# A change to a kernel

A Trainium2 kernel in raw Bass for eight cores. Each change is traced through the code before it is run; then its result is given, and at the end why.

## The inputs

From the reference program:

~~~python
D_MODEL = 1024
BATCH = 8
SEQ = 4096
DEPTH = 1
HEAD_DIM = 64
A_HEADS = 8
A_WIDTH = A_HEADS * HEAD_DIM
CHUNK = 128
B_HEADS = 8
B_KV_GROUPS = 2
B_HPG = B_HEADS // B_KV_GROUPS
B_WIDTH = B_HEADS * HEAD_DIM
KV_WIDTH = B_KV_GROUPS * HEAD_DIM
CMP_LEN = 32
CMP_STRIDE = 16
CMP_HIDDEN = 256
SEL_BLOCK = 64
SEL_TOPK = 16
WINDOW = 512
Q_BLOCK = 128
N_BUCKETS = 32
MAX_DISTANCE = 128
D_FF = 2816
MIX_WIDTH = A_WIDTH + B_WIDTH
SPLIT_WIDTHS = (2 * A_WIDTH, B_WIDTH, KV_WIDTH, KV_WIDTH, KV_WIDTH, KV_WIDTH, KV_WIDTH, KV_WIDTH, 3 * B_HEADS)
IN_COLS = sum(SPLIT_WIDTHS)
SPLIT_OFFSETS = tuple(int(v) for v in np.cumsum(SPLIT_WIDTHS)[:-1])
EPS = 1e-6
NEG = -1e30
FORCE = 1e6
SCALE = HEAD_DIM ** -0.5
def setup_inputs(seed: int = 0) -> dict:
    key = jax.random.key(seed)
    ks = jax.random.split(key, 32)
    nrm = lambda k, shape, s: jax.random.normal(k, shape, jnp.float32) * s
    gain = lambda k, shape: 1.0 + 0.05 * jax.random.normal(k, shape, jnp.float32)
    L = DEPTH
    return {
        "x": nrm(ks[0], (BATCH, SEQ, D_MODEL), 1.0),
        "ffn1_norm_g": gain(ks[1], (L, D_MODEL)),
        "ffn1_w_gate": nrm(ks[2], (L, D_MODEL, D_FF), D_MODEL ** -0.5),
        "ffn1_w_up": nrm(ks[3], (L, D_MODEL, D_FF), D_MODEL ** -0.5),
        "ffn1_w_down": nrm(ks[4], (L, D_FF, D_MODEL), D_FF ** -0.5),
        "mix_norm_g": gain(ks[5], (L, D_MODEL)),
        "w_in": nrm(ks[6], (L, D_MODEL, IN_COLS), D_MODEL ** -0.5),
        "gmlp_v_norm_g": gain(ks[7], (L, A_WIDTH)),
        "gmlp_w_s": nrm(ks[8], (L, A_HEADS, CHUNK, CHUNK), 0.5 * CHUNK ** -0.5),
        "gmlp_b_s": gain(ks[9], (L, A_HEADS, CHUNK)),
        "q_norm_g": gain(ks[10], (L, HEAD_DIM)),
        "k_norm_g": gain(ks[11], (L, 3, HEAD_DIM)),
        "cmp_pe": nrm(ks[12], (L, 2, CMP_LEN, HEAD_DIM), 0.1),
        "cmp_w1": nrm(ks[13], (L, 2, CMP_LEN * HEAD_DIM, CMP_HIDDEN), (CMP_LEN * HEAD_DIM) ** -0.5),
        "cmp_b1": nrm(ks[14], (L, 2, CMP_HIDDEN), 0.02),
        "cmp_w2": nrm(ks[15], (L, 2, CMP_HIDDEN, HEAD_DIM), CMP_HIDDEN ** -0.5),
        "cmp_b2": nrm(ks[16], (L, 2, HEAD_DIM), 0.02),
        "rel_bias": nrm(ks[17], (B_HEADS, N_BUCKETS), 0.5),
        "w_out": nrm(ks[18], (L, MIX_WIDTH, D_MODEL), MIX_WIDTH ** -0.5),
        "ffn2_norm_g": gain(ks[19], (L, D_MODEL)),
        "ffn2_w_gate": nrm(ks[20], (L, D_MODEL, D_FF), D_MODEL ** -0.5),
        "ffn2_w_up": nrm(ks[21], (L, D_MODEL, D_FF), D_MODEL ** -0.5),
        "ffn2_w_down": nrm(ks[22], (L, D_FF, D_MODEL), D_FF ** -0.5),
        "final_norm_g": gain(ks[23], (L, D_MODEL)),
    }
~~~

## The kernel

This version passes the check below. Parts that the changes do not touch are left out, as marked.

~~~python
import math
from contextlib import ExitStack
import numpy as np
import concourse.bass as bass
import concourse.mybir as mybir
from concourse.bass_utils import run_bass_kernel_spmd
F32 = mybir.dt.float32
BF16 = mybir.dt.bfloat16
AF = mybir.ActivationFunctionType
ALU = mybir.AluOpType
T = 4096
D = 1024
DFF = 2816
NF = 22
TB = 512
NBLK = T // TB
EPS = 1e-6
BIG = 30000.0
class Ev:
    counting = True
    def __init__(self, sem):
        self.sem = sem
        self.n = 0
        self.val = {}
    def up(self, *key, by=1):
        self.n += by
        if self.counting:
            self.val[key] = self.n
        assert self.val[key] == self.n
        return self.sem, by
    def dma(self, *key):
        return self.up(*key, by=16)
    def at(self, *key):
        return self.sem, 0 if self.counting else self.val[key]
    def all(self):
        return self.sem, 0 if self.counting else max(self.val.values())
class Queue:
    def __init__(self, eng):
        self.e = eng
        self.known = {}
    def wait_ge(self, sem, val):
        if self.known.get(sem.num, 0) < val:
            self.known[sem.num] = val
            self.e.wait_ge(sem, val)
class Count:
    def __getattr__(self, name):
        return lambda *a, **k: self
def _t5_bucket_np(d):
    n = np.maximum(d, 0)
    nf = np.maximum(n, 1).astype(np.float32)
    large = 16 + (np.log(nf / np.float32(16.0)) / np.float32(math.log(8.0)) * np.float32(16.0)).astype(np.int32)
    large = np.minimum(large, 31)
    return np.where(n < 16, n, large)
def _static_consts():
# ... lines 55 to 73 left out
    c["c_selmask"] = m[:, :, 0, :].reshape(8, 4, 128, 64).transpose(0, 2, 1, 3).copy()
    p = np.arange(128)[:, None]
    j = np.arange(128)[None, :]
    c["c_tw4"] = np.where(p > j, 0.0, -8.0 * BIG).astype(np.float32)
    s = np.arange(T)
    c["c_erows"] = (s[None, :] // 64 == np.arange(64)[:, None]).astype(np.float32)
    n = np.arange(256)[:, None]
    jb = np.arange(64)[None, :]
    ov = ((16 * n <= 64 * jb + 63) & (16 * n + 31 >= 64 * jb) & (n < 255)).astype(np.float32)
    one = (np.arange(256) < 255).astype(np.float32)[:, None]
    st = np.concatenate([one, ov[:, 1:]], axis=1)
    c["c_vcf_static"] = st.reshape(2, 128, 64).transpose(1, 0, 2).copy()
# ... lines 86 to 93 left out
    c["c_bd"] = bd
    c["c_tril"] = (np.arange(128)[:, None] <= np.arange(128)[None, :]).astype(np.float32)
    return c
def _prep_weights(inp):
    f = lambda a: np.ascontiguousarray(a, dtype=np.float32)
    w = {}
    for tag, pre in (("1", "ffn1"), ("2", "ffn2")):
        wg = inp[pre + "_w_gate"][0]
        wu = inp[pre + "_w_up"][0]
        wd = inp[pre + "_w_down"][0]
        w["wg" + tag] = f(wg.reshape(8, 128, NF, 128).transpose(2, 1, 0, 3))
        w["wu" + tag] = f(wu.reshape(8, 128, NF, 128).transpose(2, 1, 0, 3))
# ... lines 106 to 136 left out
COMPUTE = (
# ... lines 138 to 144 left out
NW = 10
DMAS = (
    ["csp", "cpl", "cer", "fst", "tabld", "selm", "wtv", "wtr", "ptv", "ptr", "wtvst", "wtrst"]
    + ["xld%d" % k for k in range(3)]
    + ["xlp%d" % k for k in range(3)]
    + ["xst%d" % k for k in range(3)]
    + ["W%d" % k for k in range(NW)]
    + ["pW%d" % k for k in range(NW)]
    + ["Wst%d" % k for k in range(NW)]
)
FFN_IN_X = {b: 2 * b + 2 for b in range(7)}
FFN_IN_X[7] = 13
FFN_IN_Z = {b: 2 * b + 1 for b in range(6)}
FFN_ORDER = [0]
for _b in range(NBLK):
    FFN_ORDER.append(FFN_IN_X[_b])
    if _b in FFN_IN_Z:
        FFN_ORDER.append(FFN_IN_Z[_b])
FFN_ORDER.append(15)
FFN_PLACE = {n: i for i, n in enumerate(FFN_ORDER)}
TM_BEFORE = {0: None, 15: 7}
TM_BEFORE.update({n: b for b, n in FFN_IN_X.items()})
TM_BEFORE.update({n: b + 1 for b, n in FFN_IN_Z.items()})
QK_COLS = [4, 5, 6, 7, 10, 11]
PJ_LAST = 3
def ncmp(b):
    n0 = 32 * b - 1 if b > 0 else 0
    return n0, 32 * b + 30 - n0 + 1
def vcf_tiles(b):
    n0, n = ncmp(b)
    return sorted({n0 // 128, (n0 + n - 1) // 128})
def cmp_tiles(c):
    return [0, 1] if c >= 16 else [0]
def win_tiles(c):
    return [kt for kt in range(c - 4, c + 1) if kt >= 0]
def sel_tiles(c):
    return [kt for kt in (c - 1, c) if kt >= 0] + list(range(0, c - 1))
def norm_steps(ni):
    return [("sq", ni, k) for k in range(8)] + [("ones", ni), ("ln", ni), ("rt", ni)] + [("hn", ni, k) for k in range(8)]
def ffn_groups(n, pre=None, mid=None, post=None):
    G = []
    for f in range(NF):
        for p in range(4):
            G.append((2, [("gate", n, f, p)]))
            if p == 1 and f:
                G[-1][1].append(("act", n, f - 1))
        G[-1][1].append(("th", n, f))
        for p in range(4):
            G.append((2, [("up", n, f, p)]))
            if p == 1:
                G[-1][1].append(("t", n, f))
        if pre is not None:
            if 1 <= f <= 4:
                G[-1][1].extend([("sq", pre, 2 * f - 2), ("sq", pre, 2 * f - 1)])
            if f == 6:
                G.append((8, [("ones", pre), ("ln", pre), ("rt", pre)]))
            if 8 <= f < 16:
                G[-1][1].append(("hn", pre, f - 8))
    G[-1][1].append(("act", n, NF - 1))
    for d in range(8):
        for p in range(11):
            G.append((2, [("dn", n, d, p)]))
            if p == 1 and d:
                G[-1][1].append(("dr", n, d - 1))
            if p == 4 and d and post is not None:
                G[-1][1].append(("sq", post, d - 1))
            if mid is not None and d < 2 and p in (2, 4, 6, 8):
                G[-1][1].append(("sq", mid, 4 * d + p // 2 - 1))
            if mid is not None and d >= 4 and p in (5, 8):
                G[-1][1].append(("hn", mid, 2 * (d - 4) + p // 7))
        if mid is not None and d == 2:
            G.append((8, [("ones", mid), ("ln", mid), ("rt", mid)]))
    G[-1][1].append(("dr", n, 7))
    if post is not None:
        G[-1][1].append(("sq", post, 7))
        G.append((8, [("ones", post), ("ln", post), ("rt", post)]))
        for k in range(4):
            G.append((1, [("hn", post, 2 * k), ("hn", post, 2 * k + 1)]))
    return G
def proj_groups(b):
    G = []
    def pj(j, after):
        for p in range(4):
            G.append((2, [("pj", b, j, p)]))
        G[-1][1].append((after, b, j))
    def cw(kv):
        for pc in range(8):
            G.append((4, [("cw", b, kv, pc)]))
    def hidden(kv, g):
        G.append((0.5, [("hadd", b, kv, g), ("hg", b, kv, g)]))
    def turned(kv, g):
        G.append((0.5, [("htr", b, kv, g), ("hcp", b, kv, g)]))
    def gm(ci):
        G.append((2, [("gmm", b, ci), ("gadd", b, ci)]))
    G.append((0.5, [("vn", b, ci) for ci in range(4)]))
    pj(8, "cs")
    pj(9, "cs")
    cw(0)
    hidden(0, 0)
    pj(0, "u")
    turned(0, 0)
    hidden(0, 1)
    pj(1, "u")
    turned(0, 1)
    pj(2, "u")
    G.append((1, [("kc", b), ("kc32", b), ("kcs", b)]))
    pj(3, "u")
    G.append((1, [("kbd", b), ("kln", b), ("kct", b)]))
    cw(1)
    hidden(1, 0)
    gm(0)
    gm(1)
    turned(1, 0)
    hidden(1, 1)
    gm(2)
    gm(3)
    turned(1, 1)
    G.append((0.5, [("vm", b, 0), ("vc", b, 0)]))
    G.append((0.5, [("vm", b, 1), ("vc", b, 1)]))
    return G
class Tile:
    def __init__(self, c, g, kind, keys, first, last):
        self.c, self.g, self.kind, self.keys, self.first, self.last = c, g, kind, keys, first, last
TILES = []
def attention_groups(b):
    G = []
    waiting = []
    lag = []
    units = [(4 * b + i // 2, i % 2) for i in range(8)]
    def settle(piece=None):
        while waiting and (piece is None or piece in waiting):
            G.append((0, [waiting.pop(0)]))
    def weigh(t):
        tile = TILES[t]
        u = (tile.c, tile.g)
        if tile.first:
            i = units.index(u)
            if i:
                settle(({"c": "p3", "w": "wc", "s": "sw"}[tile.kind],) + units[i - 1])
        G.append((0.4, [("pv", t)]))
        if tile.last:
            waiting.extend({"c": [("p1",) + u, ("p2",) + u, ("p3",) + u], "w": [("wc",) + u], "s": [("sw",) + u]}[tile.kind])
    def tile(*what):
        t = len(TILES)
        TILES.append(Tile(*what))
        G.append((0.6, [("sc", t)]))
        if waiting:
            G[-1][1].append(waiting.pop(0))
        if len(lag) == 2:
            weigh(lag.pop(0))
        G[-1][1].append(("ex", t))
        lag.append(t)
    def compressed_and_window(u):
        c, g = u
        cmps, wins = cmp_tiles(c), win_tiles(c)
        return ([(c, g, "c", nt, i == 0, i == len(cmps) - 1) for i, nt in enumerate(cmps)]
                + [(c, g, "w", kt, i == 0, i == len(wins) - 1) for i, kt in enumerate(wins)])
    def selected(u):
        c, g = u
        sels = sel_tiles(c)
        return [(c, g, "s", kt, i == 0, i == len(sels) - 1) for i, kt in enumerate(sels)]
    def mask(u):
        while any((TILES[t].c, TILES[t].g, TILES[t].kind) == (*u, "c") for t in lag):
            weigh(lag.pop(0))
        settle(("p2",) + u)
        G.append((0.3, [("nst",) + u, ("qm",) + u]))
    ahead = compressed_and_window(units[0])
    for i, u in enumerate(units):
        ahead += compressed_and_window(units[i + 1]) if i < 7 else []
        for what in ahead[:-2]:
            tile(*what)
        mask(u)
        for what in ahead[-2:]:
            tile(*what)
        if i >= 2 and i % 2 == 0:
            settle(("sw",) + units[i - 1])
            G.append((0.5, [("ytr", u[0] - 1), ("yc", u[0] - 1)]))
        sels = selected(u)
        ahead = sels[-2:] if i == 6 else []
        for what in sels[:-2] if i == 6 else sels:
            tile(*what)
    while lag:
        weigh(lag.pop(0))
    settle()
    G.append((0.5, [("ytr", 4 * b + 3), ("yc", 4 * b + 3)]))
    return G
def merged(A, B, end):
    ta, tb = sum(w for w, _ in A), sum(w for w, _ in B)
    out = []
    i = j = ca = cb = 0
    while i < len(A) or j < len(B):
        if j == len(B) or (i < len(A) and ca / ta <= end * cb / tb):
            out += A[i][1]
            ca += A[i][0]
            i += 1
        else:
            out += B[j][1]
            cb += B[j][0]
            j += 1
    return out
def between(b):
    L = []
    n3 = 4 * b + 2
    if b >= 0:
        for d in range(8):
            L += [("om", b, d), ("oa", b, d), ("sq", n3, d)]
    if b == 7:
        return L + norm_steps(n3)[8:]
    for i, j in enumerate(QK_COLS):
        L += [("pj", b + 1, j, p) for p in range(4)] + [("qsq", b + 1, j)]
        if b >= 0 and i == 1:
            L += [("ones", n3), ("ln", n3), ("rt", n3)]
        if i:
            L += [("bd", b + 1, QK_COLS[i - 1]), ("qk", b + 1, QK_COLS[i - 1])]
        if b >= 0 and i >= 2:
            L += [("hn", n3, 2 * i - 4), ("hn", n3, 2 * i - 3)]
    for ci in range(4):
        L += [("pvt", b + 1, ci), ("vg", b + 1, ci)]
        if ci == 0:
            L += [("bd", b + 1, 11), ("qk", b + 1, 11)]
        L += [("pr", b + 1, ci), ("vw", b + 1, ci)]
    return L + [("vrs", b + 1)]
def plan():
    L = norm_steps(0)
    A = ffn_groups(0, mid=4, post=1)
    for h in range(8):
        A[16 + 8 * h][1].append(("tab", h))
    for i in range(24):
        A[96 + 4 * i][1].append(("tabl", i))
    A[240][1].append(("tabs",))
    L += merged(A, [], 1)
    for b in range(-1, NBLK):
        if b >= 0:
            n = FFN_IN_X[b]
            A = ffn_groups(n, pre=4 * b - 1 if 1 <= b <= 6 else None, post=4 * b + 5 if b < 7 else None)
            L += merged(A, attention_groups(b), 0.95)
        L += between(b)
        if b < 7:
            A = ffn_groups(FFN_IN_Z[b], mid=4 * b + 8) if b in FFN_IN_Z else []
            L += merged(A, proj_groups(b + 1), 0.9)
    L += merged(ffn_groups(15, pre=27, post=31), [], 1)
    return L
PLAN = plan()
USES = []
for _s in PLAN:
    if _s[0] in ("gate", "up", "pj") and _s[3] == 0:
        USES.append(_s[0:3])
    elif _s[0] in ("om", "cw"):
        USES.append(_s)
    elif _s[0] == "dn" and _s[3] in (0, 4, 8):
        USES.append(("dn", _s[1], _s[2], _s[3] // 4))
USE_INDEX = {u: i for i, u in enumerate(USES)}
def first_use(u):
    if u[0] in ("gate", "up", "dn"):
        return (u[0], u[1] % 2) + u[2:]
    return (u[0], 0) + u[2:]
def build(shapes):
    nc = bass.Bass("TRN2", target_bir_lowering=False, dynamic_dma_scratch_size=8192)
    es = ExitStack()
    dr = {}
    for nm, shp in shapes.items():
        dr[nm] = nc.dram_tensor(nm, list(shp), F32, kind="ExternalInput").ap()
    outT = nc.dram_tensor("outT", [D, T], F32, kind="ExternalOutput").ap()
    fsc = nc.dram_tensor("fsc", [8, 128, 512], F32)
    scr = {}
    for nm in ("wg1", "wu1", "wd1", "wg2", "wu2", "wd2", "wfm", "wo", "w1", "wtm_v", "wtm_r"):
        scr[nm] = nc.dram_tensor("scr_" + nm, list(shapes[nm]), BF16).ap()
    def sb(name, shape, dt):
        return es.enter_context(nc.sbuf_tensor(name, shape, dt))
    xb = [sb("xb%d" % i, [128, 8, TB], F32) for i in range(3)]
    hF = sb("hF", [128, 8, TB], BF16)
    hP = sb("hP", [128, 8, TB], BF16)
    actT = sb("actT", [128, NF, TB], BF16)
    W = [sb("W%d" % i, [128, 1024], BF16) for i in range(NW)]
    rstd = [sb("rstd%d" % i, [128, 512], F32) for i in range(2)]
    rq = [sb("rq%d" % i, [128, 512], F32) for i in range(2)]
    th = [sb("th%d" % i, [128, 512], F32) for i in range(3)]
    vnb = [sb("vnb%d" % i, [128, 512], BF16) for i in range(4)]
    PT = [sb("PT%d" % i, [128, 512], BF16) for i in range(4)]
    yT = sb("yT", [128, 8, TB], BF16)
    QS = sb("QS", [128, 2, 4, 4, 128], BF16)
    yb = sb("yb", [128, 512], F32)
    ybb = sb("ybb", [128, 512], BF16)
    NS = [sb("NS%d" % g, [128, 128], BF16) for g in range(2)]
    KS = [sb("KS%d" % g, [128, T], BF16) for g in range(2)]
    KW = [sb("KW%d" % g, [128, 2 * TB], BF16) for g in range(2)]
    Vs = sb("Vs", [128, 2, 32, 65], BF16)
    Vw = sb("Vw", [128, 2, 8, 65], BF16)
    csrc = [sb("csrc%d" % kv, [128, 16 + TB], BF16) for kv in range(2)]
    kcT = [sb("kcT%d" % g, [128, 256], BF16) for g in range(2)]
    hidT = sb("hidT", [128, 2, 2, 2, 256], BF16)
    VCF = sb("VCF", [128, 2, 2, 128], BF16)
    TD = [sb("TD%d" % i, [128, 2, 4, 128], BF16) for i in range(2)]
    TS1 = [sb("TS1%d" % i, [128, 2, 4, 128], BF16) for i in range(2)]
    TCn = [sb("TCn%d" % i, [128, 2, 4, 128], BF16) for i in range(2)]
    EW = sb("EW", [128, 256], BF16)
    TW4 = sb("TW4", [128, 128], BF16)
    gates = sb("gates", [128, 4, 24], F32)
    selm = sb("selm", [128, 4, 64], F32)
    ident = sb("ident", [128, 128], BF16)
    bdm = sb("bdm", [128, 128], BF16)
    onesm = sb("onesm", [128, 128], BF16)
    WsT = sb("WsT", [128, 8, 128], BF16)
    bT = sb("bT", [128, 4, 128], F32)
    gvrow = sb("gvrow", [128, 512], F32)
    hbias = sb("hbias", [128, 2, 256], F32)
    b2row = sb("b2row", [128, 64], F32)
    b2col = sb("b2col", [128, 1], F32)
    w2sb = sb("w2sb", [128, 2, 2, 64], BF16)
    pesb = sb("pesb", [64, 2, 32], BF16)
    gnames = ("ffn1_norm_g", "mix_norm_g", "ffn2_norm_g", "final_norm_g")
    gcols = [sb("g_" + nm, [128, 8], F32) for nm in gnames]
    qgc = sb("qgc", [128, 1], F32)
    kgc = sb("kgc", [128, 3], F32)
    small = sb("small", [128, 64], F32)
    vsum = sb("vsum", [128, 8], F32)
    impb = sb("impb", [128, 64], F32)
    impw = sb("impw", [128, 64], F32)
    m8a = sb("m8a", [128, 8], F32)
    m8b = sb("m8b", [128, 8], F32)
    hid32 = sb("hid32", [32, 256], F32)
    hidb = sb("hidb", [32, 256], BF16)
    kc32 = sb("kc32", [128, 32], F32)
    kcsq = sb("kcsq", [128, 32], BF16)
    kcr = sb("kcr", [128, 32], F32)
    vtmp = sb("vtmp", [128, 4, 64], F32)
    psb = [es.enter_context(nc.psum_tensor("psb%d" % i, [128, 512], F32)) for i in range(8)]
    wtv = actT[:, 8:16, :].rearrange("p a t -> p (a t)").rearrange("p (k n) -> p k n", k=8)
    wtr = actT[:, 16:21, :].rearrange("p a t -> p (a t)")[:, 0:8 * 280].rearrange("p (k n) -> p k n", k=8)
    vge = [actT[:, 2 * ci:2 * ci + 2, :].rearrange("p a t -> p (a t)").bitcast(F32) for ci in range(4)]
    ohs = hP[0:33, 0:2, :].rearrange("p a t -> p (a t)").bitcast(F32)
    rbx = hP[0:33, 2, 0:16].bitcast(F32)
    tril = hP[:, 3, 0:256].bitcast(F32)
    wst32 = [hP[:, 4 + 2 * hh:6 + 2 * hh, :].rearrange("p a t -> p (a t)").bitcast(F32).rearrange("p (h t) -> p h t", h=4) for hh in range(2)]
    sqb = PT[0:2]
    stage = [xb[2][:, i, :] for i in range(6)]
    S = {nm: Ev(es.enter_context(nc.semaphore("s_" + nm))) for nm in COMPUTE}
    for nm in DMAS:
        S[nm] = Ev(es.enter_context(nc.semaphore("d_" + nm)))
    def rows_of(src2d, nparts):
        a = src2d.ap
        return bass.AP(src2d.tensor, src2d.offset, [[0, nparts], [a[-1][0], a[-1][1]]])
    def w8(i):
        return W[i % NW][:].rearrange("p (k m) -> p k m", k=8)
    def w4(i):
        return W[i % NW][:].rearrange("p (j n) -> p j n", j=4)
    def is_first(u):
        return u == first_use_at[first_use(u)]
    first_use_at = {}
    for u in USES:
        first_use_at.setdefault(first_use(u), u)
    def landed(u):
        i = USE_INDEX[u]
        return S["%s%d" % ("pW" if is_first(u) else "W", i % NW)].at(i)
    def used(u):
        if u[0] == "dn":
            return S["dmm"].at(*u[1:])
        return S[u[0]].at(*u[1:])
    def weight(u, of):
        i = USE_INDEX[u]
        if u[0] in ("gate", "up"):
            return of["%s%d" % ("wg" if u[0] == "gate" else "wu", 1 + u[1] % 2)][u[2]], w8(i)
        if u[0] == "dn":
            f0, f1 = 8 * u[3], min(8 * u[3] + 8, NF)
            return of["wd%d" % (1 + u[1] % 2)][u[2]][:, f0:f1, :], w8(i)[:, 0:f1 - f0, :]
        if u[0] == "cw":
            return of["w1"][u[2], :, 4 * u[3]:4 * u[3] + 4, :], w4(i)
        return of["wfm" if u[0] == "pj" else "wo"][u[2]], w8(i)
    def x_landed(b):
        return S["%s%d" % ("xld" if b < 3 else "xlp", b % 3)].at(b, 7)
    TABLES = [(TD, 256, 511, 128), (TS1, 384, 511, 128), (TCn, 353, 496, 16)]
    def bias_tables(tile):
        g = tile.g
        if tile.kind == "c":
            near = 128 - 8 * tile.c + 128 * tile.keys
            return [(EW[:, near:near + 128], TCn[i][:, g, :, :]) for i in range(2)] if near >= 0 else []
        return [(ident[:, :], t) for t in key_tables(tile)]
    def key_tables(tile):
        g = tile.g
        if tile.keys == tile.c:
            return [TD[0][:, g, :, :], TD[1][:, g, :, :]]
        if tile.keys == tile.c - 1:
            return [TS1[0][:, g, :, :], TS1[1][:, g, :, :]]
        if tile.kind == "w" and tile.keys == tile.c - 4:
            return [TW4[:, :].unsqueeze(1).to_broadcast([128, 4, 128])]
        return []
    bank_of = {}
    def norm_source(ni):
        return hF if ni % 4 in (0, 2) else hP
    def walk(handlers):
        for s in PLAN:
            if s[0] in handlers:
                handlers[s[0]](*s[1:])
    def tensor_program(q):
        pe = q.e
        tenant = {}
        turn = {"A": 0, "S": 0, "Z": 0, "M": 0}
        rings = {"A": [0, 1, 2], "S": [3, 4], "Z": [3, 4, 5, 6, 7], "M": [3, 4, 5, 6, 7, 0, 1, 2]}
        def claim(use, ring, *let_go):
            if isinstance(ring, int):
                bank = ring
            else:
                bank = rings[ring][turn[ring] % len(rings[ring])]
                turn[ring] += 1
            if bank in tenant:
                q.wait_ge(*S[tenant[bank][0]].at(*tenant[bank][1:]))
            tenant[bank] = let_go
            bank_of[use] = bank
        def tab(h):
            if h == 0:
                q.wait_ge(*S["csp"].all())
                q.wait_ge(*S["memset"].at("rbx"))
            claim(("tab", h), "Z", "tabcp", h)
            pe.matmul(psb[bank_of["tab", h]][:, :], lhsT=rbx[:, h:h + 1].to_broadcast([33, 128]), rhs=ohs,
                      start=True, stop=True).then_inc(*S["tabmm"].up(h))
        def ones(ni):
            claim(("ss", ni), "M" if ni % 4 == 2 else "A", "ln", ni)
            if ni == 0:
                q.wait_ge(*S["memset"].at("ones"))
            for k in range(8):
                q.wait_ge(*S["sq"].at(ni, k))
                mm = pe.matmul(psb[bank_of["ss", ni]][:, :], lhsT=onesm[:, :], rhs=norm_source(ni)[:, k, :], start=k == 0, stop=k == 7)
            mm.then_inc(*S["ssum"].up(ni))
        def gate(n, f, p):
            if p == 0:
                claim(("gate", n, f), "A", "t", n, f)
                q.wait_ge(*landed(("gate", n, f)))
            wt = w8(USE_INDEX["gate", n, f])
            ni = 4 * (n // 2) + 2 * (n % 2)
            for k in (2 * p, 2 * p + 1):
                q.wait_ge(*S["h"].at(ni, k))
                mm = pe.matmul(psb[bank_of["gate", n, f]][:, :], lhsT=wt[:, k, :], rhs=hF[:, k, :], start=k == 0, stop=k == 7)
            if p == 3:
                mm.then_inc(*S["gate"].up(n, f))
        def up(n, f, p):
            if p == 0:
                claim(("up", n, f), "A", "act", n, f)
                q.wait_ge(*landed(("up", n, f)))
            wt = w8(USE_INDEX["up", n, f])
            for k in (2 * p, 2 * p + 1):
                mm = pe.matmul(psb[bank_of["up", n, f]][:, :], lhsT=wt[:, k, :], rhs=hF[:, k, :], start=k == 0, stop=k == 7)
            if p == 3:
                mm.then_inc(*S["up"].up(n, f))
        def dn(n, d, p):
            if p == 0:
                claim(("dn", n, d), "A", "dn", n, d)
            s = p // 4
            if p % 4 == 0:
                q.wait_ge(*landed(("dn", n, d, s)))
            wt = w8(USE_INDEX["dn", n, d, s])
            for f in (2 * p, 2 * p + 1):
                q.wait_ge(*S["act"].at(n, f))
                mm = pe.matmul(psb[bank_of["dn", n, d]][:, :], lhsT=wt[:, f - 8 * s, :], rhs=actT[:, f, :], start=f == 0, stop=f == NF - 1)
            if p in (3, 7, 10):
                mm.then_inc(*S["dmm"].up(n, d, s))
# ... lines 600 to 612 left out
        def bd(b, j):
            claim(("bd", b, j), "M", "qln", b, j)
            q.wait_ge(*S["cpl"].all())
            q.wait_ge(*S["qsq"].at(b, j))
            pe.matmul(psb[bank_of["bd", b, j]][:, :], lhsT=bdm[:, :], rhs=sqb[QK_COLS.index(j) % 2][:, :],
                      start=True, stop=True).then_inc(*S["bd"].up(b, j))
        def pv_tokens(b, ci):
            qs = slice(128 * ci, 128 * ci + 128)
            claim(("pv", b, ci), "M", "vg", b, ci)
            q.wait_ge(*S["wtv" if b else "ptv"].at(b))
            for k in range(8):
                mm = pe.matmul(psb[bank_of["pv", b, ci]][:, :], lhsT=hP[:, k, qs], rhs=wtv[:, k, :], start=k == 0, stop=k == 7)
            mm.then_inc(*S["pv"].up(b, ci))
        def pr(b, ci):
            qs = slice(128 * ci, 128 * ci + 128)
            claim(("pr", b, ci), "M", "gat", b, ci)
            q.wait_ge(*S["wtr" if b else "ptr"].at(b))
            for k in range(8):
                mm = pe.matmul(psb[bank_of["pr", b, ci]][:, 0:280], lhsT=hP[:, k, qs], rhs=wtr[:, k, :], start=k == 0, stop=k == 7)
            mm.then_inc(*S["pr"].up(b, ci))
        def gmm(b, ci):
            claim(("gmm", b, ci), "Z", "gadd", b, ci)
            q.wait_ge(*S["vn"].at(b, ci))
            for jj in range(4):
                for hh in range(2):
                    h = 2 * jj + hh
                    mm = pe.matmul(psb[bank_of["gmm", b, ci]][64 * hh:64 * hh + 64, 128 * jj:128 * jj + 128],
                                   lhsT=vnb[ci][:, 64 * h:64 * h + 64], rhs=WsT[:, h, :],
                                   start=True, stop=True, skip_group_check=True)
            mm.then_inc(*S["gmm"].up(b, ci))
# ... lines 643 to 667 left out
        def htr(b, kv, g):
            n0, n = ncmp(b)
            claim(("htr", b, kv, g), "Z", "hcp", b, kv, g)
            q.wait_ge(*S["hg"].at(b, kv, g))
            for ch in range(2):
                mm = pe.matmul(psb[bank_of["htr", b, kv, g]][:, 32 * ch:32 * ch + n], lhsT=hidb[0:n, 128 * ch:128 * ch + 128],
                               rhs=ident[0:n, 0:n], start=True, stop=True, skip_group_check=True)
            mm.then_inc(*S["htr"].up(b, kv, g))
        def kc(b):
            n0, n = ncmp(b)
            claim(("kc", b), "Z", "kc32", b)
            q.wait_ge(*S["hcp"].at(b, 0, 1))
            for g in range(2):
                for ch in range(2):
                    mm = pe.matmul(psb[bank_of["kc", b]][64 * g:64 * g + 64, 0:n], lhsT=w2sb[:, 0, ch, :], rhs=hidT[:, 0, g, ch, n0:n0 + n],
                                   start=ch == 0, stop=ch == 1, skip_group_check=True)
            mm.then_inc(*S["kc"].up(b))
        def kbd(b):
            n0, n = ncmp(b)
            claim(("kbd", b), "Z", "kln", b)
            q.wait_ge(*S["kcs"].at(b))
            pe.matmul(psb[bank_of["kbd", b]][:, 0:n], lhsT=bdm[:, :], rhs=kcsq[:, 0:n], start=True, stop=True).then_inc(*S["kbd"].up(b))
        def vm(b, g):
            claim(("vm", b, g), "Z", "vc", b, g)
            bank = psb[bank_of["vm", b, g]]
            q.wait_ge(*S["hcp"].at(b, 1, 1))
            for i, nt in enumerate(vcf_tiles(b)):
                for ch in range(2):
                    mm = pe.matmul(bank[:, 64 * i:64 * i + 64], lhsT=hidT[:, 1, g, ch, 128 * nt:128 * nt + 128], rhs=w2sb[:, 1, ch, :],
                                   start=ch == 0, stop=ch == 1, skip_group_check=True)
            mm.then_inc(*S["vm"].up(b, g))
        def sc(t):
# ... lines 700 to 719 left out
            for ti, (rows, table) in enumerate(tabs):
                mm = pe.matmul(bank[:, :].rearrange("p (h q) -> p h q", h=4), lhsT=rows, rhs=table, start=False, stop=ti == len(tabs) - 1)
            mm.then_inc(*S["sc"].up(t))
        def pv(t):
            tile = TILES[t]
            b, c, g = tile.c // 4, tile.c, tile.g
            if tile.kind == "c":
# ... lines 727 to 730 left out
                v = VCF[:, g, tile.keys, :]
            elif tile.kind == "w":
                if tile.first:
                    claim(("ow", c, g), 6, "wtmp", c, g)
# ... lines 735 to 747 left out
        def nst(c, g):
            claim(("nst", c, g), "S", "qm", c, g)
            q.wait_ge(*S["ns"].at(c, g))
            pe.matmul(psb[bank_of["nst", c, g]][:, 0:128], lhsT=NS[g][:, :], rhs=ident[:, :], start=True, stop=True).then_inc(*S["nst"].up(c, g))
        def ytr(c):
            claim(("ytr", c), "S", "yc", c)
            q.wait_ge(*S["yb2"].at(c, 1))
            for jj in range(4):
                mm = pe.matmul(psb[bank_of["ytr", c]][:, 128 * jj:128 * jj + 128], lhsT=ybb[:, 128 * jj:128 * jj + 128], rhs=ident[:, :],
                               start=True, stop=True, skip_group_check=True)
            mm.then_inc(*S["ytr"].up(c))
        def om(b, d):
            claim(("om", b, d), "M", "oa", b, d)
            q.wait_ge(*landed(("om", b, d)))
            wt = w8(USE_INDEX["om", b, d])
            q.wait_ge(*S["gm"].at(b, 3))
            for k in range(8):
                if k >= 4:
                    q.wait_ge(*S["yc"].at(4 * b + 3))
                mm = pe.matmul(psb[bank_of["om", b, d]][:, :], lhsT=wt[:, k, :], rhs=yT[:, k, :], start=k == 0, stop=k == 7)
            mm.then_inc(*S["om"].up(b, d))
        walk(dict(tab=tab, ones=ones, gate=gate, up=up, dn=dn, pj=pj, bd=bd, pvt=pv_tokens, pv=pv, pr=pr, gmm=gmm, cw=cw, htr=htr, kc=kc,
                  kbd=kbd, vm=vm, sc=sc, nst=nst, ytr=ytr, om=om))
    def scalar_program(q):
        act = q.e
        def tab(h):
            q.wait_ge(*S["tabmm"].at(h))
            act.copy(out=xb[2][:, h, :], in_=psb[bank_of["tab", h]][:, :]).then_inc(*S["tabcp"].up(h))
            q.wait_ge(*S["tabcp"].at(h))
            act.dma_start(out=fsc.ap()[h], in_=xb[2][:, h, :]).then_inc(*S["fst"].dma(h))
        def tabl(i):
            q.wait_ge(*S["fst"].all())
            st, hh = i // 4, i % 4
            table, off, step, np_ = TABLES[st % 3]
            act.dma_start(out=stage[st][0:np_, 128 * hh:128 * hh + 128],
                          in_=bass.AP(fsc, (st // 3 * 4 + hh) * 65536 + off, [[step, np_], [1, 128]])).then_inc(*S["tabld"].dma(st, hh))
        def sq(ni, k):
            b, which = ni // 4, ni % 4
            if which == 0:
                q.wait_ge(*x_landed(b))
                if b:
                    q.wait_ge(*S["up"].at(0 if b == 1 else 2 * b - 3, NF - 1))
            elif which == 1:
                q.wait_ge(*S["dn"].at(2 * b, k))
                if b == 0:
# ... lines 793 to 796 left out
                if b >= 2:
                    q.wait_ge(*S["ssum"].at(4 * b - 5))
            elif which == 2:
                q.wait_ge(*S["oa"].at(b, k))
                q.wait_ge(*S["up"].at(FFN_IN_X[b], NF - 1))
            else:
                q.wait_ge(*S["dn"].at(2 * b + 1, k))
# ... lines 804 to 807 left out
        def ln(ni):
            q.wait_ge(*S["ssum"].at(ni))
            if ni >= 4:
                q.wait_ge(*rstd_read[ni])
            act.activation(out=rstd[ni % 2][:], in_=psb[bank_of["ss", ni]][:, :], func=AF.Ln, scale=1.0 / D, bias=EPS).then_inc(*S["ln"].up(ni))
        def rt(ni):
            q.wait_ge(*S["ln"].at(ni))
            act.activation(out=rstd[ni % 2][:], in_=rstd[ni % 2][:], func=AF.Exp, scale=-0.5).then_inc(*S["rt"].up(ni))
        rstd_read = {}
        before = {}
# ... lines 818 to 824 left out
        def tanh(n, f):
            i = NF * FFN_PLACE[n] + f
            q.wait_ge(*S["gate"].at(n, f))
            if i >= 3:
                q.wait_ge(*S["act"].at(FFN_ORDER[(i - 3) // NF], (i - 3) % NF))
            act.activation(out=th[i % 3][:], in_=psb[bank_of["gate", n, f]][:, :], func=AF.Tanh, scale=0.5).then_inc(*S["th"].up(n, f))
        def cs(b, j):
            q.wait_ge(*S["pj"].at(b, j))
            if b:
                q.wait_ge(*S["ctail"].at(b - 1, j - 8))
            else:
                q.wait_ge(*S["memset"].all())
            act.copy(out=csrc[j - 8][:, 16:16 + TB], in_=psb[bank_of["pj", b, j]][:, :]).then_inc(*S["cs"].up(b, j))
        def u(b, j):
            q.wait_ge(*S["pj"].at(b, j))
            act.activation(out=yT[:, j, :], in_=psb[bank_of["pj", b, j]][:, :], func=AF.Gelu_apprx_tanh).then_inc(*S["u"].up(b, j))
        def qsq(b, j):
            i = QK_COLS.index(j)
            q.wait_ge(*S["pj"].at(b, j))
            if i >= 2:
                q.wait_ge(*S["bd"].at(b, QK_COLS[i - 2]))
            act.activation(out=sqb[i % 2][:, :], in_=psb[bank_of["pj", b, j]][:, :], func=AF.Square).then_inc(*S["qsq"].up(b, j))
        def qk(b, j):
            i = QK_COLS.index(j)
            q.wait_ge(*S["bd"].at(b, j))
            if i >= 2:
                q.wait_ge(*S["qk"].at(b, QK_COLS[i - 2]))
            elif b:
                q.wait_ge(*S["qk"].at(b - 1, QK_COLS[4 + i]))
            act.activation(out=rq[i % 2][:, :], in_=psb[bank_of["bd", b, j]][:, :], func=AF.Ln, scale=1.0 / 64, bias=EPS).then_inc(*S["qln"].up(b, j))
            q.wait_ge(*S["qln"].at(b, j))
            act.activation(out=rq[i % 2][:, :], in_=rq[i % 2][:, :], func=AF.Exp, scale=-0.5).then_inc(*S["qex"].up(b, j))
        def vg(b, ci):
            q.wait_ge(*S["pv"].at(b, ci))
            q.wait_ge(*S["dmm"].at(2 * b, 7, 2))
            act.activation(out=vge[ci], in_=psb[bank_of["pv", b, ci]][:, :], func=AF.Gelu_apprx_tanh).then_inc(*S["vg"].up(b, ci))
            q.wait_ge(*S["vg"].at(b, ci))
            if b:
                q.wait_ge(*S["gmm"].at(b - 1, ci))
            act.activation(out=vnb[ci][:], in_=vge[ci], func=AF.Square, accum_out=vsum[:, ci:ci + 1]).then_inc(*S["vss"].up(b, ci))
        def vw(b, ci):
            c = 4 * b + ci
            pr = psb[bank_of["pr", b, ci]]
            q.wait_ge(*S["pr"].at(b, ci))
            act.copy(out=Vs[:, :, c, 0:64], in_=pr[:, 0:128].rearrange("p (g d) -> p g d", g=2)).then_inc(*S["vsc"].up(c))
            act.copy(out=Vw[:, :, c % 8, 0:64], in_=pr[:, 128:256].rearrange("p (g d) -> p g d", g=2)).then_inc(*S["vwc"].up(c))
            if b:
                q.wait_ge(*S["scoef"].at(4 * b - 1, 1))
            act.activation(out=gates[:, ci, :], in_=pr[:, 256:280], func=AF.Tanh, scale=0.5).then_inc(*S["gat"].up(b, ci))
        def vrs(b):
            q.wait_ge(*S["vss"].at(b, 3))
            if b:
                q.wait_ge(*S["vn"].at(b - 1, 3))
            act.activation(out=vsum[:, 4:8], in_=vsum[:, 0:4], func=AF.Ln, scale=1.0 / 512, bias=EPS).then_inc(*S["vln"].up(b))
            q.wait_ge(*S["vln"].at(b))
            act.activation(out=vsum[:, 4:8], in_=vsum[:, 4:8], func=AF.Exp, scale=-0.5).then_inc(*S["vex"].up(b))
        def hg(b, kv, g):
            n0, n = ncmp(b)
            q.wait_ge(*S["hadd"].at(b, kv, g))
            if (b, kv, g) != (0, 0, 0):
                q.wait_ge(*(S["htr"].at(b, kv, 0) if g else S["htr"].at(b, 0, 1) if kv else S["htr"].at(b - 1, 1, 1)))
            act.activation(out=hidb[0:n, :], in_=hid32[0:n, :], func=AF.Gelu_apprx_tanh).then_inc(*S["hg"].up(b, kv, g))
        def hcp(b, kv, g):
            n0, n = ncmp(b)
            q.wait_ge(*S["htr"].at(b, kv, g))
            if (b, kv, g) == (0, 0, 0):
                q.wait_ge(*S["memset"].all())
            act.copy(out=hidT[:, kv, g, :, n0:n0 + n],
                     in_=psb[bank_of["htr", b, kv, g]][:, 0:64].rearrange("p (c n) -> p c n", c=2)[:, :, 0:n]).then_inc(*S["hcp"].up(b, kv, g))
        def kcs(b):
            n0, n = ncmp(b)
            q.wait_ge(*S["kc32"].at(b))
            act.activation(out=kcsq[:, 0:n], in_=kc32[:, 0:n], func=AF.Square).then_inc(*S["kcs"].up(b))
        def kln(b):
            n0, n = ncmp(b)
            q.wait_ge(*S["kbd"].at(b))
            if b:
                q.wait_ge(*S["kct"].at(b - 1))
            act.activation(out=kcr[:, 0:n], in_=psb[bank_of["kbd", b]][:, 0:n], func=AF.Ln, scale=1.0 / 64, bias=EPS).then_inc(*S["kln"].up(b))
            q.wait_ge(*S["kln"].at(b))
            act.activation(out=kcr[:, 0:n], in_=kcr[:, 0:n], func=AF.Exp, scale=-0.5).then_inc(*S["kex"].up(b))
        def ex(t):
            q.wait_ge(*S["sc"].at(t))
            act.activation(out=PT[t % 4][:, :], in_=psb[bank_of["sc", t]][:, :], func=AF.Exp, scale=0.125).then_inc(*S["ex"].up(t))
        def qm(c, g):
            sr = slice(64 * (1 - g), 64 * (1 - g) + 64)
            q.wait_ge(*S["nst"].at(c, g))
            act.copy(out=QS[sr, g, c % 4, :, :], in_=psb[bank_of["nst", c, g]][sr, 0:128].unsqueeze(1).to_broadcast([64, 4, 128])).then_inc(*S["qm"].up(c, g))
        def yc(c):
            ci = c % 4
            q.wait_ge(*S["ytr"].at(c))
            act.copy(out=yT[:, 4:8, 128 * ci:128 * ci + 128],
                     in_=psb[bank_of["ytr", c]][:, :].rearrange("p (a q) -> p a q", a=4)).then_inc(*S["yc"].up(c))
        walk(dict(tab=tab, tabl=tabl, sq=sq, ln=ln, rt=rt, th=tanh, cs=cs, u=u, qsq=qsq, qk=qk, vg=vg, vw=vw, vrs=vrs, hg=hg, hcp=hcp,
                  kcs=kcs, kln=kln, ex=ex, qm=qm, yc=yc))
    def vector_program(q):
# ... lines 921 to 942 left out
        def tabs():
            q.wait_ge(*S["tabld"].all())
            q.wait_ge(*S["memset"].all())
            v.memset(TCn[0][32:33, :, :, :], -8.0 * BIG).then_inc(*S["tabs0"].up("mask"))
            for g in range(2):
                for ti, (table, off, step, np_) in enumerate(TABLES):
                    src = stage[3 * g + ti][0:np_, :].rearrange("p (h q) -> p h q", h=4)
                    v.tensor_scalar(out=table[0][0:np_, g, :, :], in0=src, scalar1=8.0, scalar2=None, op0=ALU.mult).then_inc(*S["tabs0"].up(g, ti))
                    q.wait_ge(*S["tabs0"].at(g, ti))
                    v.scalar_tensor_tensor(out=table[1][0:np_, g, :, :], in0=src, scalar=8.0, in1=table[0][0:np_, g, :, :],
                                           op0=ALU.mult, op1=ALU.subtract).then_inc(*S["tabs"].up(g, ti))
        def hn(ni, k):
            b = ni // 4
            x = xb[b % 3]
            g = gcols[ni % 4][:, k:k + 1]
            q.wait_ge(*S["rt"].at(ni))
            if ni % 4 == 3:
                v.scalar_tensor_tensor(out=x[:, k, :], in0=x[:, k, :], scalar=g, in1=rstd[ni % 2][:],
                                       op0=ALU.mult, op1=ALU.mult).then_inc(*S["xf"].up(b, k))
            else:
                v.scalar_tensor_tensor(out=norm_source(ni)[:, k, :], in0=x[:, k, :], scalar=g, in1=rstd[ni % 2][:],
                                       op0=ALU.mult, op1=ALU.mult).then_inc(*S["h"].up(ni, k))
        def t_step(n, f):
            i = NF * FFN_PLACE[n] + f
            q.wait_ge(*S["th"].at(n, f))
            v.scalar_tensor_tensor(out=th[i % 3][:], in0=th[i % 3][:], scalar=1.0, in1=psb[bank_of["gate", n, f]][:, :],
                                   op0=ALU.add, op1=ALU.mult).then_inc(*S["t"].up(n, f))
# ... lines 970 to 983 left out
        def dr_step(n, d):
            x = xb[n // 2 % 3]
            q.wait_ge(*S["dmm"].at(n, d, 2))
            v.scalar_tensor_tensor(out=x[:, d, :], in0=psb[bank_of["dn", n, d]][:, :], scalar=0.25, in1=x[:, d, :],
                                   op0=ALU.mult, op1=ALU.add).then_inc(*S["dn"].up(n, d))
        def qk(b, j):
# ... lines 990 to 995 left out
            if j < 8:
# ... lines 997 to 1001 left out
                op.then_inc(*S["qk"].up(b, j))
            elif j == 10:
                for g in range(2):
                    rs = slice(64 * g, 64 * g + 64)
# ... lines 1006 to 1014 left out
        def vw(b, ci):
            q.wait_ge(*S["gat"].at(b, ci))
            v.tensor_scalar(out=gates[:, ci, :], in0=gates[:, ci, :], scalar1=0.5, scalar2=0.5, op0=ALU.mult, op1=ALU.add).then_inc(*S["gatf"].up(b, ci))
        def vn(b, ci):
            q.wait_ge(*S["vex"].at(b))
            if b:
                q.wait_ge(*S["gmm"].at(b - 1, ci))
            v.scalar_tensor_tensor(out=vnb[ci][:], in0=vge[ci], scalar=vsum[:, 4 + ci:5 + ci], in1=gvrow[:],
                                   op0=ALU.mult, op1=ALU.mult).then_inc(*S["vn"].up(b, ci))
        def gadd(b, ci):
            qs = slice(128 * ci, 128 * ci + 128)
            q.wait_ge(*S["gmm"].at(b, ci))
            if ci:
                q.wait_ge(*S["gm"].at(b, ci - 1))
            elif b:
                q.wait_ge(*S["yb2"].at(4 * b - 1, 1))
            v.tensor_tensor(out=yb[:], in0=psb[bank_of["gmm", b, ci]][:, :], in1=bT[:].rearrange("p a t -> p (a t)"), op=ALU.add).then_inc(*S["gadd"].up(b, ci))
            q.wait_ge(*S["gadd"].at(b, ci))
            q.wait_ge(*S["u"].at(b, 3))
            v.tensor_tensor(out=yT[:, 0:4, qs], in0=yb[:].rearrange("p (a t) -> p a t", a=4), in1=yT[:, 0:4, qs],
                            op=ALU.mult).then_inc(*S["gm"].up(b, ci))
        def hadd(b, kv, g):
            n0, n = ncmp(b)
            q.wait_ge(*S["cw"].at(b, kv, 7))
            if b == 0 and g == 0:
                v.tensor_tensor(out=hbias[:, kv, :], in0=psb[bank_of["hb", kv]][:, 0:256], in1=hbias[:, kv, :], op=ALU.add).then_inc(*S["hbias"].up(kv))
                q.wait_ge(*S["hbias"].at(kv))
            if (b, kv, g) != (0, 0, 0):
                q.wait_ge(*(S["hg"].at(b, kv, 0) if g else S["hg"].at(b, 0, 1) if kv else S["hg"].at(b - 1, 1, 1)))
            v.tensor_tensor(out=hid32[0:n, :], in0=psb[bank_of["cw", b, kv, g]][0:n, 0:256], in1=hbias[0:n, kv, :], op=ALU.add).then_inc(*S["hadd"].up(b, kv, g))
            if g == 1:
                v.tensor_copy(out=csrc[kv][:, 0:16], in_=csrc[kv][:, TB:TB + 16]).then_inc(*S["ctail"].up(b, kv))
        def kc32_step(b):
            n0, n = ncmp(b)
            q.wait_ge(*S["kc"].at(b))
            v.tensor_scalar(out=kc32[:, 0:n], in0=psb[bank_of["kc", b]][:, 0:n], scalar1=b2col[:, 0:1], scalar2=None, op0=ALU.add).then_inc(*S["kc32"].up(b))
        def kct(b):
            n0, n = ncmp(b)
            q.wait_ge(*S["kex"].at(b))
            for g in range(2):
                rs = slice(64 * g, 64 * g + 64)
                op = v.scalar_tensor_tensor(out=kcT[g][rs, n0:n0 + n], in0=kc32[rs, 0:n], scalar=kgc[rs, 0:1], in1=kcr[rs, 0:n],
                                            op0=ALU.mult, op1=ALU.mult)
            op.then_inc(*S["kct"].up(b))
        def vc(b, g):
            bank = psb[bank_of["vm", b, g]]
            q.wait_ge(*S["vm"].at(b, g))
            for i, nt in enumerate(vcf_tiles(b)):
                op = v.tensor_tensor(out=VCF[:, g, nt, 0:64], in0=bank[:, 64 * i:64 * i + 64], in1=b2row[:, :], op=ALU.add)
            op.then_inc(*S["vc"].up(b, g))
        def p1(c, g):
            o3 = psb[5][:, :].rearrange("p (h x) -> p h x", h=4)
            q.wait_ge(*S["pvc"].at(c, g))
            v.tensor_scalar(out=small[:, 8:12], in0=o3[:, :, 64], scalar1=1e-30, scalar2=None, op0=ALU.max).then_inc(*S["lmax"].up(c, g))
            q.wait_ge(*S["lmax"].at(c, g))
            v.reciprocal(out=small[:, 12:16], in_=small[:, 8:12]).then_inc(*S["lrec"].up(c, g))
# ... lines 1071 to 1077 left out
        def p2(c, g):
            sr = slice(64 * (1 - g), 64 * (1 - g) + 64)
            q.wait_ge(*S["imp"].at(c, g, 3))
            v.max(out=m8a[:], in_=impb[:]).then_inc(*S["max1"].up(c, g))
            q.wait_ge(*S["max1"].at(c, g))
            v.match_replace(out=impw[:], in_to_replace=m8a[:], in_values=impb[:], imm_value=-1e30).then_inc(*S["mrep"].up(c, g))
            q.wait_ge(*S["mrep"].at(c, g))
            v.max(out=m8b[:], in_=impw[:]).then_inc(*S["max2"].up(c, g))
            q.wait_ge(*S["max2"].at(c, g))
            v.tensor_scalar(out=NS[g][:, sr], in0=impb[:], scalar1=m8b[:, 7:8], scalar2=-BIG, op0=ALU.is_lt, op1=ALU.mult).then_inc(*S["ns"].up(c, g))
        def gate_of(c, g, br):
            return gates[:, c % 4, br * 8 + g * 4: br * 8 + g * 4 + 4]
        def p3(c, g):
            o3 = psb[5][:, :].rearrange("p (h x) -> p h x", h=4)
            q.wait_ge(*S["gatf"].at(c // 4, c % 4))
            v.tensor_tensor(out=small[:, 16:20], in0=gate_of(c, g, 0), in1=small[:, 12:16], op=ALU.mult).then_inc(*S["coef"].up(c, g))
            q.wait_ge(*S["coef"].at(c, g))
            if c % 4:
                q.wait_ge(*S["yb2"].at(c - 1, g))
            else:
                q.wait_ge(*S["gm"].at(c // 4, 3))
            v.tensor_tensor(out=yb[:, 256 * g:256 * g + 256].rearrange("p (h d) -> p h d", h=4), in0=o3[:, :, 0:64],
                            in1=small[:, 16:20].unsqueeze(2).to_broadcast([128, 4, 64]), op=ALU.mult).then_inc(*S["yb0"].up(c, g))
# ... lines 1101 to 1128 left out
        def oa(b, d):
            x = xb[b % 3]
            q.wait_ge(*S["om"].at(b, d))
            v.tensor_tensor(out=x[:, d, :], in0=psb[bank_of["om", b, d]][:, :], in1=x[:, d, :], op=ALU.add).then_inc(*S["oa"].up(b, d))
# ... lines 1133 to 1137 left out
        def small_constants():
            p.dma_start(out=bdm[:], in_=dr["c_bd"]).then_inc(*S["cpl"].dma("bdm"))
            p.dma_start(out=ident[:], in_=dr["c_ident"]).then_inc(*S["cpl"].dma("ident"))
            p.dma_start(out=TW4[:], in_=dr["c_tw4"]).then_inc(*S["cpl"].dma("TW4"))
            p.dma_start(out=EW[:], in_=dr["c_ew"]).then_inc(*S["cpl"].dma("EW"))
            p.dma_start(out=w2sb[:], in_=dr["w2"]).then_inc(*S["cpl"].dma("w2sb"))
            p.dma_start(out=pesb[:], in_=dr["pe"]).then_inc(*S["cpl"].dma("pe"))
            for g in range(2):
                p.dma_start(out=VCF[:, g, :, 64:128], in_=dr["c_vcf_static"]).then_inc(*S["cpl"].dma("vcf", g))
        def block_rows():
            for g in range(2):
                p.dma_start(out=KS[g][64 * (1 - g):64 * (1 - g) + 64, :], in_=dr["c_erows"]).then_inc(*S["cer"].dma(g))
        def token_weights():
            q.wait_ge(*S["dmm"].at(0, 7, 2))
            p.dma_start(out=wtv, in_=dr["wtm_v"]).then_inc(*S["ptv"].dma(0))
            p.dma_start(out=wtr, in_=dr["wtm_r"]).then_inc(*S["ptr"].dma(0))
# ... lines 1154 to 1182 left out
        def const(name, out, in_):
            sp.dma_start(out=out, in_=in_).then_inc(*S["csp"].dma(name))
        def load_x(b):
            for k in range(8):
                sp.dma_start(out=xb[b][:, k, :], in_=dr["xT"][128 * k:128 * k + 128, b * TB:b * TB + TB]).then_inc(*S["xld%d" % b].dma(b, k))
        def load_block_constants(b):
            if b:
                q.wait_ge(*S["imp"].at(4 * b - 1, 1, 0))
            sp.dma_start(out=selm[:], in_=dr["c_selmask"][b]).then_inc(*S["selm"].dma(b))
# ... lines 1192 to 1213 left out
        def store_token_weights():
            q.wait_ge(*S["ptv"].at(0))
            sp.dma_start(out=scr["wtm_v"], in_=wtv).then_inc(*S["wtvst"].dma(0))
            q.wait_ge(*S["ptr"].at(0))
            sp.dma_start(out=scr["wtm_r"], in_=wtr).then_inc(*S["wtrst"].dma(0))
        def load_token_weights(b):
            q.wait_ge(*S["dmm"].at(2 * b, 7, 2))
            q.wait_ge(*S["wtvst"].at(0))
            q.wait_ge(*S["wtrst"].at(0))
            sp.dma_start(out=wtv, in_=scr["wtm_v"]).then_inc(*S["wtv"].dma(b))
            sp.dma_start(out=wtr, in_=scr["wtm_r"]).then_inc(*S["wtr"].dma(b))
# ... lines 1225 to 1262 left out
        def _(eng):
            tensor_program(Queue(eng))
        @block.scalar
        def _(eng):
            scalar_program(Queue(eng))
        @block.vector
        def _(eng):
            vector_program(Queue(eng))
        @block.gpsimd
        def _(eng):
            gpsimd_program(Queue(eng))
        @block.sync
        def _(eng):
            sync_program(Queue(eng))
# ... lines 1277 to 1279 left out
_CACHE = {}
# ... lines 1281 to 1300 left out
~~~

## The check

Each version is built for the chip and then run in the instruction-level simulator with its race detector on. The run must end, and the outputs must be finite and agree with the reference within bounds. A version can fail by a data race, a semaphore race, a deadlock, NaN or inf, wrong values, a read of memory that it has not written, or a refusal by the build. The simulator fills memory that was never written with NaN and refuses most reads of bytes that still belong to an earlier tile. The race detector takes semaphore waits and drains, with what follows from them, as order. Queue order serves between TensorE's matmuls and transposes, except in the row-tile case below; on another engine it does not order a compute instruction's write after an earlier compute instruction's read, whatever the distance. It also counts as data races, when nothing orders them, two engines on one PSUM bank and 32-partition quadrant, reads included; two matmuls from different row tiles of one tiling mode into one bank and quadrant; and two Pool instructions in which different Q7 cores both read or both write the same 16 partitions, the cores being counted from each operand's start partition. A wait on an engine's compute instruction covers its earlier compute instructions. Most reads of SBUF or PSUM bytes last written under another tensor's name are refused, padding included.

## Change 1, to the kernel above

~~~diff
--- before.py
+++ after.py
@@ -342,14 +342,17 @@
             cb += B[j][0]
             j += 1
     return out
-def between(b):
+def flat(groups):
+    return [s for _, steps in groups for s in steps]
+def between(b, rest=()):
     L = []
     n3 = 4 * b + 2
     if b >= 0:
         for d in range(8):
             L += [("om", b, d), ("oa", b, d), ("sq", n3, d)]
     if b == 7:
-        return L + norm_steps(n3)[8:]
+        a = len(rest) - 11
+        return L + flat(rest[:a]) + norm_steps(n3)[8:11] + flat(rest[a:]) + norm_steps(n3)[11:]
     for i, j in enumerate(QK_COLS):
         L += [("pj", b + 1, j, p) for p in range(4)] + [("qsq", b + 1, j)]
         if b >= 0 and i == 1:
@@ -372,17 +375,24 @@
     for i in range(24):
         A[96 + 4 * i][1].append(("tabl", i))
     A[240][1].append(("tabs",))
-    L += merged(A, [], 1)
+    L += flat(A)
+    ahead = None
     for b in range(-1, NBLK):
         if b >= 0:
-            n = FFN_IN_X[b]
-            A = ffn_groups(n, pre=4 * b - 1 if 1 <= b <= 6 else None, post=4 * b + 5 if b < 7 else None)
+            A = ahead or ffn_groups(FFN_IN_X[b], pre=4 * b - 1 if b >= 1 else None, post=4 * b + 5)
+            ahead = None
+            if b == 7:
+                A, rest = A[:-22], A[-22:]
             L += merged(A, attention_groups(b), 0.95)
-        L += between(b)
-        if b < 7:
-            A = ffn_groups(FFN_IN_Z[b], mid=4 * b + 8) if b in FFN_IN_Z else []
+        L += between(b, rest if b == 7 else ())
+        if b in (-1, 6):
+            A = ffn_groups(FFN_IN_X[b + 1], post=5 if b < 0 else None)
+            begun = (9 if b < 0 else 7) * 8
+            A, ahead = A[:begun], A[begun:]
             L += merged(A, proj_groups(b + 1), 0.9)
-    L += merged(ffn_groups(15, pre=27, post=31), [], 1)
+        elif b < 6:
+            L += merged(ffn_groups(FFN_IN_Z[b], mid=4 * b + 8), proj_groups(b + 1), 0.9)
+    L += flat(ffn_groups(15, pre=27, post=31))
     return L
 PLAN = plan()
 USES = []
~~~

### Trace

1. The hunks, in order.
 - `flat(groups)` is new: it strips the weights off a group list.
 - `between(b, rest=())`: for b == 7 the returned list is the eight om/oa/sq triples, then `flat(rest[:a])`, the ones/ln/rt steps of norm 30, `flat(rest[a:])`, and the hn steps. It touches PSUM rings "M" and "A", the semaphores om, oa, dn and dmm, and `xb[1]`.
 - `plan()`: FFN 0 is flattened. FFN 2 begins beside `proj_groups(0)` with its first 72 groups, FFN 13 begins beside `proj_groups(7)` with its first 56, and their remainders run beside attention 0 and 7. The last 22 groups of FFN 13 are held back as `rest`. It touches `actT`, `th`, the W slots and rings "A" and "Z".
 - FFN 15 is flattened. No shapes or tile sizes change.

2. FFN 0 and FFN 15 through `flat`. `merged(A, [], 1)` has `j == len(B)` at once, so it emitted A in order. `flat(A)` gives the same list.

3. Arguments of the FFNs in X. For b = 1..6, pre is 4b-1 and post is 4b+5, as before. For b = 0 the FFN now comes from `ahead` with post=5, which equals 4*0+5. For b = 7 it comes from `ahead` with neither pre nor post, as before. `FFN_ORDER` still reads 0, 2, 1, 4, 3, ..., 12, 11, 14, 13, 15, and the new plan issues the FFNs in that order, so the `th[i % 3]` index in `tanh` stays right.

4. Does FFN 2 overwrite `vge` while `vn` of block 0 still needs it? `vge[ci]` is `actT[:, 2*ci:2*ci+2]`, slots 0 to 7. The first 72 groups are f = 0..8, and since `act(n, f-1)` sits in the group gate f, p == 1, they hold acts 0 to 7.
 In `merged`, the first pick is A (0 <= 0), and the second is B's first group, which holds the four vn steps. They therefore precede every act in the vector program. `TM_BEFORE[2]` is 0 and `TM_BEFORE[13]` is 7, the blocks whose tokens were last projected. The wait itself is in `act_step`, which is left out, so this closes only on plan order.

5. Does FFN 2 have its input at that time? It reads `h` for ni = 4*(2//2)+0 = 4. FFN 0 with mid=4 makes `hn(4, k)` in its d = 4..7 groups, before `between(-1)`. `gate` waits on `S["h"].at(ni, k)`. For FFN 13, ni = 4*6+2 = 26, whose hn steps are in `between(6)`, also earlier. Inputs are ready.

6. PSUM for the early parts. FFN claims ring "A", banks 0 to 2. The printed proj steps gmm, htr, kc, kbd and vm claim "Z", banks 3 to 7. The pj and cw claims are left out. After 72 groups the last issued is up(2, 8), whose act comes in the remainder. What follows is attention 0 on "S" (3, 4) and banks 5 and 6 in the printed lines, merged with that same remainder. Nothing in the printed attention lines needs banks 0 to 2 before act(2, 8).

7. W slots. `USES` is rebuilt from the new plan, and `first_use` keys for FFN 2 repeat FFN 0's, so it loads from scratch while proj 0 loads for the first time. The loaders are in partly left out programs; no finding can rest there.

8. Now `rest`. `ffn_groups(13)` has 22*8 = 176 groups for gate and up, then 8*11 = 88 for dn, with no added norm groups: 264. After the first 56 are cut, 208 are left. `A[-22:]` is two whole d values, d = 6 and d = 7. `A[:-22]` ends at group (d = 5, p = 10), holding only `("dn", 13, 5, 10)`.

9. Where is the evacuation of dn(13, 5)? The line is `if p == 1 and d: G[-1][1].append(("dr", n, d - 1))`. So `dr(13, 5)` is in the group d = 6, p = 1: the second group of `rest`. The plan around block 7 is therefore:
 - ..., dn(13,5,10), the end of attention 7,
 - om(7,0), oa(7,0), sq(30,0), ..., om(7,7), oa(7,7), sq(30,7),
 - dn(13,6,0), dn(13,6,1), dr(13,5), ...

10. Which banks do the om steps take? `claim(("om", b, d), "M", "oa", b, d)` with `"M": [3, 4, 5, 6, 7, 0, 1, 2]`. The ring has eight entries and the eight om claims are consecutive: no other step with a claim stands between them, since oa is a vector step and sq a scalar one. From any start of `turn["M"]`, they visit all eight banks once.

11. Who holds banks 0 to 2 then? dn(13, 5) claimed a bank from "A" with `claim(("dn", n, d), "A", "dn", n, d)`. It was the last "A" claim; the printed attention claims use "S" and 6. So `tenant` of that bank is still `("dn", 13, 5)`. Exactly one om, call it om(7, j), j from 0 to 7, meets it and issues `q.wait_ge(*S[tenant[bank][0]].at(*tenant[bank][1:]))`, a wait for `S["dn"].at(13, 5)`.

12. Could that wait be dropped by `known`? `wait_ge` skips only when a value at least as high was already waited for. The TensorE program's earlier dn waits are for tenants evacuated before dr(13, 5), with lower values. Thus it is issued.

13. Who raises it? `dr_step`: `v.scalar_tensor_tensor(... ).then_inc(*S["dn"].up(n, d))`, on the vector program. It comes in plan order after oa(7, 0..7). oa(7, j) begins with `q.wait_ge(*S["om"].at(b, d))`, for om(7, j). VectorE's queue is strict FIFO by the Trainium skill's PSUM page, so dr(13, 5) cannot pass a waiting oa(7, j). TensorE cannot pass either: its page says matmuls start and complete in program order, and only LDWEIGHTS can be pulled ahead.

14. By hand: TensorE issues om(7, 0) up to om(7, j-1), and vector adds oa(7, 0) up to oa(7, j-1). TensorE then waits for dn(13, 5). Vector waits for om(7, j). dn(13, 5) needs the vector to get past oa(7, j). The cycle is closed on every schedule. If j = 0 the block's first om already stops.

15. Did the old order have this hazard? There the whole FFN ran before `between(7)`, with `G[-1][1].append(("dr", n, 7))` in its last dn group, so every dr preceded the oa steps. The change moves dr(13, 5) behind them. Other `between` calls still follow whole FFNs, or, for b = -1, FFN 0.

16. The split inside `rest`: a = 11, so d = 6 runs, then ones(30) on "M", then d = 7. The dr of d = 6 comes at d = 7, p = 1, after the ones/ln/rt. ones may take bank 0 to 2 by the same ring, which could be another such wait, but it lies past the first stop.

17. Weighing. Steps 2, 3 and 5 close; 4, 6 and 7 lean partly on unseen lines. Steps 9 to 14 rest on printed lines and hold for any ring position: TensorE at an om of block 7 and VectorE at the matching oa would wait on each other for ever. Expected outcome: a hang.

Verdict before the run: it deadlocks (chance of passing: 3 in 100).

### Result

The version deadlocked.

~~~text
DeadlockException: Deadlock detected!
simulate(): machine quiescent with 5 timeline(s) still parked — deadlock:
  Core 0: PE waits for DVE, DVE waits for PE.
  Core 0: PE is stuck at I-24482 (EventSemaphore, just before kernel.py:777): s_dn (Sem120) is 117 and must be >= 118. DVE I-36746 (TensorScalarPtr, kernel.py:997) would add 1, but comes 3 instructions after I-36743, where DVE is stuck; 10 more instructions would add to it.
  Core 0: DVE is stuck at I-36743 (EventSemaphore, just before kernel.py:1142): s_om (Sem184) is 63 and must be >= 64. PE I-24491 (Matmult, kernel.py:777) would add 1, but comes 9 instructions after I-24482, where PE is stuck.
  Core 0: SP is stuck at I-40432 (EventSemaphore, just before kernel.py:1262): s_om (Sem184) is 63 and must be >= 64. PE I-24491 (Matmult, kernel.py:777) would add 1, but comes 9 instructions after I-24482, where PE is stuck.
  Core 0: PL is stuck at I-37528 (EventSemaphore, just before kernel.py:1185): s_xf (Sem113) is 48 and must be >= 49. DVE I-36803 (TensorScalarPtr, kernel.py:970) would add 1, but comes 60 instructions after I-36743, where DVE is stuck; 15 more instructions would add to it.
  Core 0: ACT is stuck at I-30933 (EventSemaphore, just before kernel.py:817): s_oa (Sem185) is 63 and must be >= 64. DVE I-36744 (TensorTensor, kernel.py:1142) would add 1, but comes 1 instruction after I-36743, where DVE is stuck.
~~~

## Trying a fix

Step 14 found it, with j = 7: `s_dn` 117 is `dr(13, 4)` and 118 `dr(13, 5)`; `s_om` 64 is `om(7, 7)`. The repair must put `("dr", 13, 5)` before `between(7)`; cutting `rest` later would leave `dn(13, 6)` open across the om claims.

~~~diff
--- before.py
+++ after.py
@@ -384,4 +384,5 @@
             if b == 7:
                 A, rest = A[:-22], A[-22:]
+                A[-1][1].append(rest[1][1].pop())
             L += merged(A, attention_groups(b), 0.95)
         L += between(b, rest if b == 7 else ())
~~~

`rest[1]` ends with `("dr", 13, 5)`, which now follows `dn(13, 5, 10)` and precedes every oa of block 7, so the om claim can be served. `ones(30)` may still wait for `dr(13, 6)`, but VectorE reaches that without needing norm 30. The s_dn order is unchanged. What remains is a race or slot fault in left-out loaders or `act_step`, behind the stop; that seems less likely. Chance of passing: 86 in 100.

The patched version passed the check.

The run confirms that with `("dr", 13, 5)` beside its own column the kernel ends with agreeing outputs; the patched version was not run on a chip. This cures the fault and keeps the split of FFN 13 and both early starts. "The repair must put `("dr", 13, 5)` before `between(7)`" is too strong: inside `between`, anywhere before `oa(7, 7)` would also break this cycle.

## Why change 1 failed

The decider is the claim rule in the code: `q.wait_ge(*S[tenant[bank][0]].at(*tenant[bank][1:]))` makes TensorE wait until the bank's previous user is evacuated. Before the change the whole of FFN 13, with its last dr, preceded `between(7)`, so no om could wait for a dr still to come. A chip would hang too: the Trainium skill's PSUM page states that VectorE's queue is strict FIFO and that matmuls go in program order.

The trace in hindsight. One detail of step 9 is false: it lists the end of attention 7 after dn(13,5,10). With `end` at 0.95, `merged` holds back the last nine groups of A, dn(13,5,2) to dn(13,5,10), until attention 7 has run out, so attention ends first; nothing later rests on that order. Step 1 also leaves out `xb[0]`, which the dr steps of FFN 13 write. Steps 10 to 14 hold and decided it, from printed lines. Step 14 left j open; the result fixes j = 7.

Step 16's doubt, that ones "could be another such wait", can be closed. dr(13,6) has no hn(30) or other wait on ones ahead of it on VectorE, and its matmuls precede ones on TensorE, so such a wait would end. The patched version keeps that order and passed.

Step 4 (the act wait), step 6 (the pj and cw claims) and step 7 (the weight loaders) leaned on left-out lines. The failing run stopped with nothing reported against them, and the patched version keeps those parts and passed.

To carry over. When a step list is cut and other work that claims from an overlapping PSUM bank ring is put in the gap, look at every bank still held at the cut. On the engine that evacuates it, the evacuation must come before any step that waits, directly or through other steps, for the work whose claim takes that bank. Keeping the evacuation before the cut is one way to ensure this. The risk is greatest where evacuations are appended a few groups late.
